# A change to a kernel

A Trainium2 kernel in raw Bass. Each change is traced through the code before it is run; then its result is given, and at the end why.

## The inputs

From the reference program:

~~~python
D_MODEL = 1024
BATCH = 1
SEQ = 4096
DEPTH = 1
N_META = 16
N_Q_HEADS = 8
N_KV_HEADS = 2
HEAD_DIM = 64
Q_GROUP = N_Q_HEADS // N_KV_HEADS
ATTN_DIM = N_Q_HEADS * HEAD_DIM
KV_DIM = N_KV_HEADS * HEAD_DIM
WINDOW = 128
BLK = 128
PAD = BLK - N_META
N_BUCKETS = 32
MAX_DISTANCE = 128
CONV_CH = D_MODEL // 2
CONV_W = 3
IN_PROJ = ATTN_DIM + 2 * KV_DIM + 3 * CONV_CH
MIX_DIM = ATTN_DIM + CONV_CH
SPLITS = (ATTN_DIM, ATTN_DIM + KV_DIM, ATTN_DIM + 2 * KV_DIM,
          ATTN_DIM + 2 * KV_DIM + CONV_CH, ATTN_DIM + 2 * KV_DIM + 2 * CONV_CH)
N_GROUPS = 4
EXPERTS_PER_GROUP = 8
N_EXPERTS = N_GROUPS * EXPERTS_PER_GROUP
TOP_K = 2
D_EXPERT = D_MODEL // 2
MOE_BLK = 128
EPS = 1e-6
NEG_INF = -1e30
kernel_name = 'hymba_swa_sink_shortconv_hier_moe'
_drawn_inputs = setup_inputs
def setup_inputs(seed: int = 0) -> dict:
    key = jax.random.key(seed)
    ks = jax.random.split(key, 20)
    f32 = jnp.float32
    def nrm(k, shape, scale):
        return jax.random.normal(k, shape, f32) * scale
    def gain(k, shape):
        return 1.0 + 0.02 * jax.random.normal(k, shape, f32)
    return {
        'x': nrm(ks[0], (BATCH, SEQ, D_MODEL), 1.0),
        'meta_tokens': nrm(ks[1], (N_META, D_MODEL), 1.0),
        'rel_bias': nrm(ks[2], (N_BUCKETS, N_Q_HEADS), 0.2),
        'mix_norm_g': gain(ks[3], (DEPTH, D_MODEL)),
        'w_in': nrm(ks[4], (DEPTH, D_MODEL, IN_PROJ), D_MODEL ** -0.5),
        'q_norm_g': gain(ks[5], (DEPTH, HEAD_DIM)),
        'k_norm_g': gain(ks[6], (DEPTH, HEAD_DIM)),
        'attn_sinks': nrm(ks[7], (DEPTH, N_Q_HEADS), 0.5),
        'conv_w': nrm(ks[8], (DEPTH, CONV_W, CONV_CH), CONV_W ** -0.5),
        'attn_out_norm_g': gain(ks[9], (DEPTH, ATTN_DIM)),
        'conv_out_norm_g': gain(ks[10], (DEPTH, CONV_CH)),
        'w_out': nrm(ks[11], (DEPTH, MIX_DIM, D_MODEL), MIX_DIM ** -0.5),
        'ffn_norm_g': gain(ks[12], (DEPTH, D_MODEL)),
        'w_group_router': nrm(ks[13], (DEPTH, D_MODEL, N_GROUPS), D_MODEL ** -0.5),
        'b_group_router': nrm(ks[14], (DEPTH, N_GROUPS), 0.01),
        'w_expert_router': nrm(ks[15], (DEPTH, D_MODEL, N_GROUPS, EXPERTS_PER_GROUP), D_MODEL ** -0.5),
        'b_expert_router': nrm(ks[16], (DEPTH, N_GROUPS, EXPERTS_PER_GROUP), 0.01),
        'w_gate': nrm(ks[17], (DEPTH, N_EXPERTS, D_MODEL, D_EXPERT), D_MODEL ** -0.5),
        'w_up': nrm(ks[18], (DEPTH, N_EXPERTS, D_MODEL, D_EXPERT), D_MODEL ** -0.5),
        'w_down': nrm(ks[19], (DEPTH, N_EXPERTS, D_EXPERT, D_MODEL), D_EXPERT ** -0.5),
    }
def setup_inputs(seed=0):
    import zlib
    import numpy as np
    out = dict(_drawn_inputs(seed))
    spreads = {}
    factors = {'q_norm_g': 2.948,
     'k_norm_g': 2.941,
     'attn_sinks': 64.0,
     'attn_out_norm_g': 11.251,
     'conv_out_norm_g': 10.965,
     'b_group_router': 25.205,
     'b_expert_router': 21.337,
     'ffn_norm_g': 6.099}
    for name, (base, spread) in spreads.items():
        noise = np.random.default_rng([zlib.crc32(name.encode()), seed]).standard_normal(out[name].shape)
        drawn = base * np.exp(spread * noise) if base else spread * noise
        out[name] = __import__('jax').numpy.asarray(drawn.astype(out[name].dtype))
    for name, factor in factors.items():
        out[name] = (out[name] * factor).astype(out[name].dtype)
    return out
~~~

## The kernel

This version passes the check below. Parts that the changes do not touch are left out, as marked.

~~~python
import math
from contextlib import ExitStack
import numpy as np
import concourse.bass as bass
from concourse import mybir
ALU = mybir.AluOpType
ACT = mybir.ActivationFunctionType
F32 = mybir.dt.float32
F32R = mybir.dt.float32r
F16 = mybir.dt.float16
BF16 = mybir.dt.bfloat16
I32 = mybir.dt.int32
AX = mybir.AxisListType.X
RMAX = bass.bass_isa.ReduceOp.max
P = 128
D = 1024
KD = D // P
# ... lines 18 to 20 left out
HEADS, KV, HD = 8, 2, 64
# ... lines 22 to 24 left out
O_K, O_B, O_C, O_H = 512, 768, 1280, 1792
BUCKETS = 32
GROUPS, PER_GROUP, E = 4, 8, 32
# ... lines 28 to 32 left out
XS = 256.0
# ... lines 34 to 37 left out
def constants():
# ... lines 39 to 49 left out
    half = BUCKETS // 2
# ... lines 51 to 57 left out
class Weights:
# ... lines 59 to 64 left out
    def half(self, which, k, c0, width):
# ... lines 66 to 68 left out
    def spare(self, n):
        return self.slots[:, KD, :].bitcast(F32)[:, 0:n]
class Signal:
    def __init__(self, sem, per=1, first=1):
        self.sem, self.per, self.first = sem, per, first
# ... lines 74 to 78 left out
def after(eng, signal, t, part=None):
    value = signal.at(t, part)
    if not isinstance(value, int) or value > 0:
        eng.wait_ge(signal.sem, value)
def hold(eng, passed):
    eng.sem_inc(passed, 1)
def build(nc, x, meta_tokens, rel_bias, mix_norm_g, w_in, q_norm_g, k_norm_g, attn_sinks, conv_w,
# ... lines 86 to 94 left out
    with ExitStack() as keep:
# ... lines 96 to 109 left out
        psA, psB, psC, psD, psE, psF, psG, psH = (
# ... lines 111 to 115 left out
def mixer(nc, ctx, env):
# ... lines 117 to 123 left out
    psA, psB, psC, psD, psE, psF, psG, psH = (env[f"ps{c}"] for c in "ABCDEFGH")
    def sb(name, shape, dt=F32):
        return ctx.enter_context(nc.sbuf_tensor(name, shape, dt))
    def sig(name, per=1, first=1):
        return Signal(ctx.enter_context(nc.semaphore(name)), per, first)
# ... lines 129 to 135 stand in the diff
    bias = sb("bias", [P, HEADS, 2 * P])
    sinks = sb("sinks", [P, HEADS])
    g_mix, g_out = sb("g_mix", [P, KD]), sb("g_out", [P, KD])
# ... lines 139 to 141 left out
    xt, xres = sb("xt", [P, D]), sb("xres", [P, D])
    xT_hi, xT_lo = sb("xT_hi", [P, KD, P], F16), sb("xT_lo", [P, KD, P], F16)
    dump = sb("dump", [P, D], BF16)
# ... lines 145 to 148 left out
    qT, kT = sb("qT", [P, HEADS * P], F32R), sb("kT", [P, 2, KV, 2 * P], F32R)
    vst, V = sb("vst", [P, KV, 2, HD], F16), sb("V", [P, 2, KV, 2, HD], F16)
    Cs, Bs, u = sb("Cs", [P, CC]), sb("Bs", [P, CC]), sb("u", [P, CC])
    um, yc = sb("um", [P, 2, CC]), sb("yc", [P, CC])
    prob = sb("prob", [P, HEADS, 2 * P])
    both_probT = w_in_split.spare(HEADS * 2 * P).bitcast(F16).rearrange("p (a h c q) -> p a h c q", a=2, h=HEADS, c=2)
    probT_hi, probT_lo = both_probT[:, 0], both_probT[:, 1]
# ... lines 156 to 162 stand in the diff
    both16 = sb("both16", [P, E], F16)
    running = sb("running", [P, E])
    rs = sb("rs", [P, 24])
    tok = sb("tok", [P, 1])
    slot = sb("slot", [P, 2], I32)
    entry = sb("entry", [P, 2, 2], I32)
# ... lines 169 to 171 left out
    ss_k, ln_k, r_k = stat[:, 36:38], stat[:, 38:40], stat[:, 40:42]
    soft = sb("soft", [P, 48])
    top, ntop, psum_, sink_d, sink_e, den = (soft[:, 8 * n:8 * n + 8] for n in range(6))
# ... lines 175 to 180 stand in the diff
    blank = sig("blank", 1, 0)
    xT_ps, xTh, xTl = sig("xT_ps", 2, 0), sig("xTh", 2, 0), sig("xTl", 2, 0)
    pq, pkv, pc, ph, pb = sig("pq"), sig("pkv", 1, 0), sig("pc", 1, 0), sig("ph", 1, 0), sig("pb")
    q_sq, q_ss, q_rs, q_n = sig("q_sq"), sig("q_ss"), sig("q_rs", 2), sig("q_n")
    q_hi, q_lo, kT_hi = sig("q_hi"), sig("q_lo"), sig("kT_hi", 1, 0)
    k_sq, k_ss, k_rs, k_n = sig("k_sq", 1, 0), sig("k_ss", 1, 0), sig("k_rs", 2, 0), sig("k_n", 2, 0)
    v_sq, v_cols, v_bound, v_rooted, v_scaled = (sig(n).sem for n in "v_sq v_cols v_bound v_rooted v_scaled".split())
    v_hi, v_st, v_prev, v_cur = sig("v_hi", 1, 0), sig("v_st", 1, 0), sig("v_prev"), sig("v_cur", 1, 0)
    qT_ps, kT_ps, qT_act, qT_dve, k_prev, kT_s = (
        sig("qT_ps", 2), sig("kT_ps", 1, 0), sig("qT_act"), sig("qT_dve"), sig("k_prev"), sig("kT_s", 1, 0))
    c_sb, u_s, u_out, um_in, b_sb = (
        sig("c_sb", 1, 0), sig("u_s", 1, 0), sig("u_out", 16, 0), sig("um_in", 32), sig("b_sb"))
    s_ps, s_sb, n_top, p_sb, sink_ds, sink_es = (
        sig("s_ps", 4), sig("s_sb", 8), sig("n_top", 4), sig("p_sb", 8), sig("sink_ds"), sig("sink_es"))
    pT_ps, pT_act, pT_dve, den_s = sig("pT_ps", 4), sig("pT_act", 4), sig("pT_dve", 4), sig("den_s", 3)
    o_ps, a_s, o_lo, a_rs, a_n = sig("o_ps"), sig("a_s", 3), sig("o_lo", 2), sig("a_rs", 3), sig("a_n")
    cv, c_rs, c_n = sig("cv", 6), sig("c_rs", 3), sig("c_n")
    mT_ps, mTh, mTl = sig("mT_ps", 2), sig("mTh", 2), sig("mTl", 2)
# ... lines 199 to 207 stand in the diff
    hot2_s, counted = sig("hot2_s"), sig("counted", 2)
    (small_in, g_in, cst_in, hot_in, dve_step, pool_step, spread, band_ps, band_sb, band_out, band_in, filled,
     zeroed) = (sig(n).sem for n in "small_in g_in cst_in hot_in dve_step pool_step spread band_ps band_sb "
                "band_out band_in filled zeroed".split())
    w_chunk = {n: [sig(f"w_{n}_{k}").sem for k in range(KD)] for n in ("in", "out")}
    l1_done, bound, all_bound, scaled, hi_done, lo_done = (
        {n: sig(f"{what}_{n}").sem for n in ("in", "out")} for what in
        ("l1_done", "bound", "all_bound", "scaled", "hi_done", "lo_done"))
    splits = {"in": w_in_split, "out": w_out_split}
# ... lines 217 to 219 left out
    sI = sb("sI", [P, 8], I32)
# ... lines 221 to 236 left out
    def _(sp):
# ... lines 238 to 240 left out
        def load_gains():
# ... lines 242 to 244 left out
            for half in range(2):
                sp.dma_start(gk[64 * half:64 * half + 64, 0:1], q_norm_g.rearrange("o d -> d o"), allow_slow_non_contiguous=True).then_inc(g_in, 16)
                sp.dma_start(gk[64 * half:64 * half + 64, 1:2], k_norm_g.rearrange("o d -> d o"), allow_slow_non_contiguous=True).then_inc(g_in, 16)
        def load_small():
            sp.dma_start(sinks[:], bcast(attn_sinks, HEADS)).then_inc(small_in, 16)
            sp.dma_start(b_rt[:, 0:GROUPS], bcast(b_group_router, GROUPS)).then_inc(small_in, 16)
            sp.dma_start(b_rt[:, GROUPS:], bcast(b_expert_router, E)).then_inc(small_in, 16)
            sp.dma_start(g_ffn[:], bcast(ffn_norm_g, D)).then_inc(small_in, 16)
            sp.dma_start(w_cv[:].rearrange("p a c -> p (a c)"), bcast(conv_w, 3 * CC)).then_inc(small_in, 16)
            for k in range(KD):
                sp.dma_start(w_rt[:, k, 0:GROUPS], w_group_router[0, k * P:(k + 1) * P, :]).then_inc(small_in, 16)
                sp.dma_start(w_rt[:, k, GROUPS:], w_expert_router[0, k * P:(k + 1) * P].rearrange(
                    "p g e -> p (g e)")).then_inc(small_in, 16)
# ... lines 258 to 300 left out
    def _(pe):
        def split_mm(ps, left, name, n, fresh=False, chunks=range(KD)):
            weights, width = splits[name], ps.shape[1]
            for k in chunks:
                if fresh:
                    part = 2 * k + 1 + int(n >= weights.cut)
                    pe.wait_ge(hi_done[name], part)
                    pe.wait_ge(lo_done[name], part)
                for j, (l, r) in enumerate(((0, 0), (0, 1), (1, 0))):
# ... lines 310 to 315 stand in the diff
            nc.tensor.matmul(banks[head][:, 0:BW], rbx[head // 4][0:BUCKETS + 1, head % 4 * P:(head % 4 + 1) * P], hot,
                             start=True, stop=True).then_inc(band_ps, 1)
        pe.wait_ge(cst_in, 16)
        xT, mT = (xT_hi, xT_lo), (mT_hi, mT_lo)
        def body(t):
            proj, attn, route = live(t + 1, 0), live(t, 1), live(t - 1, 1)
            full = proj and live(t + 1, 1)
            new_in, new_out = isinstance(t, int) and t == -1, isinstance(t, int) and t == 1
            if proj:
                if new_in:
                    pe.wait_ge(band_sb, HEADS)
                after(pe, xn_s, t + 1)
                after(pe, h_s, t - 1)
                after(pe, qT_act, t)
                after(pe, c_sb, t)
                for b, ps in enumerate((psE, psF)):
                    for c in range(4):
                        k = 4 * b + c
                        m = nc.tensor.transpose(ps[:, c * P:(c + 1) * P], xt[:, k * P:(k + 1) * P], ident)
                    m.then_inc(xT_ps.sem, 1)
# ... lines 336 to 351 stand in the diff
                            m = nc.tensor.matmul(ps[:, i * 256:(i + 1) * 256], qT[:, hd * P:(hd + 1) * P],
                                                 kT[:, half, hd // 4, :], start=(half == 0), stop=(half == 1 and not first))
                        if first:
                            m = nc.tensor.matmul(ps[:, i * 256:(i + 1) * 256], cst[0:1, C_ONE:C_ONE + P],
# ... lines 356 to 367 stand in the diff
                after(pe, xTl, t + 1)
            if full:
                after(pe, b_sb, t)
                split_mm(psG[:, :], xT, "in", 0).then_inc(pq.sem, 1)
            if attn:
                for j, ps in enumerate((psA, psB, psC, psD)):
# ... lines 374 to 376 left out
                        m = nc.tensor.transpose(ps[:, i * P:(i + 1) * P], prob[:, hd, c * P:(c + 1) * P], ident)
                    m.then_inc(pT_ps.sem, 1)
            if proj:
# ... lines 380 to 387 stand in the diff
                    m = nc.tensor.matmul(psG[:, 0:P], cst[:, C_ONE:C_ONE + P], w_sq[:, k, :], start=(k == 0), stop=(k == KD - 1))
                m.then_inc(v_cols, 1)
            if attn:
                after(pe, v_cur, t)
                for hd in range(HEADS):
                    after(pe, pT_dve, t, hd // 2 + 1)
                    kv, ps, at = hd // 4, (psE, psA)[hd // 4], hd % 4 * P
                    for c, half in ((0, 0), (0, 1), (1, 1), (1, 0)):
                        m = nc.tensor.matmul(ps[:, at:at + (P, HD)[half]], both_probT[:, half, hd, c, :],
# ... lines 397 to 404 stand in the diff
                after(pe, counted, t - 2)
                if proj:
                    after(pe, v_st, t + 1)
# ... lines 408 to 425 stand in the diff
                after(pe, pT_dve, t)
                after(pe, a_s, t)
                for n, ps in enumerate((psD, psE)):
                    split_mm(ps[:, :], mT, "out", n * 512, new_out).then_inc(h_ps.sem, 1)
            if full:
                after(pe, q_sq, t + 1)
                after(pe, q_n, t + 1)
                split_mm(psG[:, :], xT, "in", O_B).then_inc(pb.sem, 1)
            if proj:
# ... lines 435 to 438 left out
                for kv in range(KV):
                    m = nc.tensor.transpose(psH[:, kv * P:(kv + 1) * P], kn[:, kv, :, :].rearrange("p a d -> p (a d)"), ident)
                m.then_inc(kT_ps.sem, 1)
            if full:
# ... lines 443 to 458 stand in the diff
                    m.then_inc(hT_ps.sem, 1)
        schedule(pe, body)
    @block.scalar
    def _(act):
        s = nc.scalar
        def rstd(signal, t, ss, ln, r, width):
            s.activation(ln, ss, ACT.Ln, bias=eps, scale=1.0 / width).then_inc(signal.sem, 1)
            after(act, signal, t, signal.per - 1)
            s.activation(r, ln, ACT.Exp, scale=-0.5).then_inc(signal.sem, 1)
# ... lines 468 to 475 left out
        def split_hi(n):
            w = splits[n]
            act.wait_ge(scaled[n], 1)
            for k in range(KD):
                for part in range(2):
# ... lines 481 to 483 left out
                    s.activation(w.half(0, k, lo, hi - lo), w.raw(k, lo, hi), ACT.Copy,
                                 scale=g_of[n][:, k:k + 1]).then_inc(hi_done[n], 1)
                if n == "in":
# ... lines 487 to 489 left out
                    s.activation(w_sq[:, k, :], w.half(0, k, O_V, KV * HD), ACT.Square, scale=2.0 ** -15).then_inc(v_sq, 1)
        s.preload_act_table_set("natural_log_exp_and_others")
        act.wait_ge(cst_in, 16)
        def body(t):
            proj, attn, route = live(t + 1, 0), live(t, 1), live(t - 1, 1)
            full = proj and live(t + 1, 1)
            if proj:
                after(act, pb, t)
                after(act, ph, t)
                for b, ps in enumerate((psE, psF)):
                    after(act, xT_ps, t + 1, b + 1)
                    s.activation(xT_hi[:, 4 * b:4 * b + 4, :].rearrange("p k c -> p (k c)"), ps[:, :], ACT.Copy,
                                 scale=XS).then_inc(xTh.sem, 1)
# ... lines 503 to 514 left out
            if live(t + 2, 0):
# ... lines 516 to 521 left out
                s.activation(xt[:], xt[:], ACT.Copy, scale=r_x).then_inc(xn_s.sem, 1)
            if full:
                after(act, pq, t + 1)
                after(act, q_lo, t)
                s.activation(qsq[:], psG[:, :], ACT.Square, scale=inv_in).then_inc(q_sq.sem, 1)
            if attn:
                for b, ps in enumerate((psA, psB, psC, psD)):
                    after(act, pT_ps, t, b + 1)
                    after(act, o_ps, t - 1)
# ... lines 531 to 537 stand in the diff
                after(act, q_ss, t + 1)
                rstd(q_rs, t + 1, ss_q, ln_q, r_q, HD)
            if proj:
                after(act, pkv, t + 1)
                after(act, k_ss, t)
                s.activation(ksq[:], psH[:, 0:P], ACT.Square, scale=inv_in).then_inc(k_sq.sem, 1)
                if isinstance(t, int) and t == -1:
# ... lines 545 to 547 left out
                    s.activation(v_root, v_root, ACT.Exp, scale=0.5).then_inc(v_rooted, 1)
                    act.wait_ge(v_scaled, 5)
                after(act, v_cur, t)
                s.activation(vst[:, :, 0, :], psH[:, P:2 * P].rearrange("p (h d) -> p h d", h=KV), ACT.Copy,
                             scale=v_scale).then_inc(v_hi.sem, 1)
# ... lines 553 to 555 left out
            if full:
                after(act, q_n, t + 1)
                after(act, qT_ps, t)
                s.activation(q2[:, :, 0, :], qn[:].rearrange("p (h d) -> p h d", h=HEADS), ACT.Copy).then_inc(q_hi.sem, 1)
            if isinstance(t, int) and t == -1:
                bounds("out")
            if attn:
# ... lines 563 to 568 left out
                s.activation(yc[:], yc[:], ACT.Copy, scale=r_c).then_inc(c_n.sem, 1)
                after(act, a_s, t)
                s.activation(dump[:, 0:AD], a[:], ACT.Square, accum_out=ss_a).then_inc(a_rs.sem, 1)
                after(act, a_rs, t, 1)
                after(act, a_n, t - 1)
                rstd(a_rs, t, ss_a, ln1[1], r_a, AD)
# ... lines 575 to 581 stand in the diff
                after(act, u_s, t)
                s.activation(Cs[:], psF[:, :], ACT.Copy, scale=inv_in).then_inc(c_sb.sem, 1)
            if attn:
                after(act, h_ps, t - 1)
                for i, ps in enumerate((psA, psB)):
                    after(act, mT_ps, t, i + 1)
                    s.activation(mT_hi[:, 4 * i:4 * i + 4, :].rearrange("p k c -> p (k c)"), ps[:, :], ACT.Copy,
                                 scale=XS).then_inc(mTh.sem, 1)
                after(act, h_s, t)
# ... lines 591 to 593 left out
                rstd(h_rs, t, ss_h, ln1[3], r_h, D)
            if full:
                after(act, pb, t + 1)
                after(act, cv, t)
                if isinstance(t, int) and t == 0:
                    act.wait_ge(band_out, 16 * len(band_places))
                s.activation(Bs[:], psG[:, :], ACT.Copy, scale=inv_in).then_inc(b_sb.sem, 1)
                after(act, qT_ps, t + 1, 1)
# ... lines 602 to 610 stand in the diff
    @block.gpsimd
    def _(pool):
        g = nc.gpsimd
# ... lines 614 to 617 left out
        fill = xres[:].bitcast(I32).rearrange("p (r j w) -> p r j w", r=4, w=2)
        pool.iota(fill[:, :, :, 0], pattern=[[0, 4], [1, P]], base=SEQ, channel_multiplier=0).then_inc(pool_step, 1)
        pool.wait_ge(pool_step, 3)
        for part in range(2):
            pool.dma_start(table[part * E * CAP // 2:(part + 1) * E * CAP // 2].rearrange("(p r) w -> p (r w)", p=P),
                           fill.rearrange("p r j w -> p (r j w)")).then_inc(filled, 16)
        for c in range(2):
            pool.dma_start(hn_dram[SEQ:SEQ + P, c * CC:(c + 1) * CC], yc[:]).then_inc(zeroed, 16)
            pool.dma_start(out[SEQ:SEQ + P, c * CC:(c + 1) * CC], yc[:]).then_inc(zeroed, 16)
        pool.wait_ge(band_sb, HEADS)
# ... lines 628 to 640 stand in the diff
        def body(t):
            proj, attn, route = live(t + 1, 0), live(t, 1), live(t - 1, 1)
            if isinstance(t, int) and t == 1:
                pool.wait_ge(small_in, 16 * 21)
            if attn:
                after(pool, um_in, t)
                after(pool, u_s, t)
                after(pool, mT_ps, t - 1)
                g.tensor_tensor(yc[:], u[:], w_cv[:, 2, :], ALU.mult).then_inc(cv.sem, 1)
                g.tensor_tensor(um[:, 0, :], um[:, 0, :], w_cv[:, 1, :], ALU.mult).then_inc(cv.sem, 1)
                g.tensor_tensor(um[:, 1, :], um[:, 1, :], w_cv[:, 0, :], ALU.mult).then_inc(cv.sem, 1)
                after(pool, cv, t, 3)
                g.tensor_tensor(yc[:], yc[:], um[:, 0, :], ALU.add).then_inc(cv.sem, 1)
                after(pool, cv, t, 4)
                g.tensor_tensor(yc[:], yc[:], um[:, 1, :], ALU.add).then_inc(cv.sem, 1)
                after(pool, cv, t, 5)
                after(pool, b_sb, t)
                g.tensor_tensor(yc[:], yc[:], Bs[:], ALU.mult).then_inc(cv.sem, 1)
# ... lines 659 to 668 left out
            if route:
                after(pool, rt2, t - 1)
                hold(pool, pool_held)
                for n in range(2):
                    g.indirect_dma_start(table, bass.IndirectOffsetOnAxis(ap=slot[:, n:n + 1], axis=0),
                                         entry[:, n, :], None, bounds_check=E * CAP - 1).then_inc(listed.sem, 16)
# ... lines 675 to 677 left out
    def _(dve):
        v = nc.vector
        steps = [0]
        def set_up(ins):
            steps[0] += 1
            ins.then_inc(dve_step, 1)
            dve.wait_ge(dve_step, steps[0])
# ... lines 685 to 701 left out
        def scale_of_values():
            dve.wait_ge(v_cols, 1)
            v.tensor_reduce(v_max, psG[:, 0:P], AX, ALU.max).then_inc(v_bound, 1)
# ... lines 705 to 707 left out
            v.tensor_scalar(sI[:, 4:5], v_root.bitcast(I32), 0x7F800000, None, ALU.bitwise_and).then_inc(v_scaled, 1)
            dve.wait_ge(v_scaled, 1)
            v.tensor_scalar(sI[:, 5:6], sI[:, 4:5], float(30 << 23), None, ALU.max).then_inc(v_scaled, 1)
            dve.wait_ge(v_scaled, 2)
            v.tensor_scalar(v_scale.bitcast(I32), sI[:, 5:6], -1.0, float(239 << 23), ALU.mult, ALU.add).then_inc(v_scaled, 1)
            v.tensor_scalar(inv_v.bitcast(I32), sI[:, 5:6], float(1 << 23), None, ALU.add).then_inc(v_scaled, 1)
# ... lines 714 to 719 stand in the diff
            dve.wait_ge(l1_done[n], KD)
# ... lines 721 to 727 stand in the diff
            set_up(v.tensor_scalar(inverse.bitcast(I32), sI[:, 2 + c:3 + c], float(-(22 << 23)), None, ALU.add))
            v.tensor_scalar(g_of[n][:], g_of[n][:], power, None, ALU.mult).then_inc(scaled[n], 1)
            dve.wait_ge(scaled[n], 1)
            for k in range(KD):
                for part in range(2):
                    lo, hi = w.cols(part)
                    dve.wait_ge(hi_done[n], 2 * k + part + 1)
                    v.scalar_tensor_tensor(w.half(1, k, lo, hi - lo), w.raw(k, lo, hi), g_of[n][:, k:k + 1],
                                           w.half(0, k, lo, hi - lo), ALU.mult, ALU.subtract).then_inc(lo_done[n], 1)
        def body(t):
            proj, attn, route = live(t + 1, 0), live(t, 1), live(t - 1, 1)
            full = proj and live(t + 1, 1)
            def lo_half(out, ps, hi, signal):
                v.scalar_tensor_tensor(out.rearrange("p k c -> p (k c)"), ps[:, :], XS,
                                       hi.rearrange("p k c -> p (k c)"), ALU.mult, ALU.subtract).then_inc(signal.sem, 1)
            if proj:
                after(dve, pb, t)
                after(dve, ph, t)
                for b, ps in enumerate((psE, psF)):
                    after(dve, xTh, t + 1, b + 1)
                    lo_half(xT_lo[:, 4 * b:4 * b + 4, :], ps, xT_hi[:, 4 * b:4 * b + 4, :], xTl)
            if isinstance(t, int) and t == -1:
                dve.wait_ge(g_in, 16 * 7)
                set_up(v.scalar_tensor_tensor(g_qk[:, 0:1], gk[:, 0:1], HD ** -0.5, gk[:, 1:2], ALU.mult, ALU.mult))
            if isinstance(t, int) and t in (-1, 0):
# ... lines 753 to 759 stand in the diff
                after(dve, den_s, t - 1)
                for j, ps in enumerate((psA, psB, psC, psD)):
                    after(dve, s_ps, t, j + 1)
                    hold(dve, dve_held)
                    for i in range(2):
                        hd = 2 * j + i
                        v.tensor_tensor_reduce(prob[:, hd, :], ps[:, i * 256:(i + 1) * 256], bias[:, hd, :], 1.0,
                                               sinks[:, hd:hd + 1], ALU.add, ALU.max,
                                               top[:, hd:hd + 1]).then_inc(s_sb.sem, 1)
                    after(dve, s_sb, t, 2 * j + 2)
                    v.tensor_scalar(ntop[:, 2 * j:2 * j + 2], top[:, 2 * j:2 * j + 2], -1.0, None,
                                    ALU.mult).then_inc(n_top.sem, 1)
                after(dve, n_top, t)
                v.tensor_tensor(sink_d, sinks[:], ntop, ALU.add).then_inc(sink_ds.sem, 1)
            if route:
                n1 = [0]
                def step(ins):
                    n1[0] += 1
                    ins.then_inc(rt1.sem, 1)
                    after(dve, rt1, t - 1, n1[0])
# ... lines 780 to 786 stand in the diff
                step(v.tensor_reduce(m4, cand[:, 0:GROUPS], AX, ALU.max))
                step(v.tensor_scalar(oh4[:], w4, m4, None, ALU.is_equal))
                step(v.tensor_scalar(pen4[:], oh4[:], -NEG, NEG, ALU.mult, ALU.add))
                step(v.tensor_tensor(lm[:].rearrange("p (g e) -> p g e", g=GROUPS),
                                     lgb[:, GROUPS:].rearrange("p (g e) -> p g e", g=GROUPS),
                                     pen4[:].unsqueeze(2).to_broadcast([P, GROUPS, PER_GROUP]), ALU.add))
                step(v.tensor_reduce(v1, lm[:], AX, ALU.max))
                step(v.scalar_tensor_tensor(cand[:], lm[:], v1, w32, ALU.is_equal, ALU.mult))
                step(v.tensor_reduce(m1, cand[:], AX, ALU.max))
                step(v.tensor_scalar(hot1[:], w32, m1, None, ALU.is_equal))
# ... lines 797 to 805 left out
            if attn:
                for b, ps in enumerate((psA, psB, psC, psD)):
                    after(dve, pT_act, t, b + 1)
                    v.scalar_tensor_tensor(probT_lo[:, 2 * b:2 * b + 2].rearrange("p a c q -> p (a c q)"), ps[:, :], PS,
                                           probT_hi[:, 2 * b:2 * b + 2].rearrange("p a c q -> p (a c q)"),
                                           ALU.mult, ALU.subtract).then_inc(pT_dve.sem, 1)
                after(dve, sink_es, t)
                after(dve, p_sb, t)
                v.tensor_tensor(den, psum_, sink_e, ALU.add).then_inc(den_s.sem, 1)
# ... lines 815 to 817 left out
                v.tensor_scalar(den, den, inv_v, None, ALU.mult).then_inc(den_s.sem, 1)
            if full:
# ... lines 820 to 824 left out
                v.tensor_reduce(ss_q, qsq[:].rearrange("p (h d) -> p h d", h=HEADS), AX, ALU.add).then_inc(q_ss.sem, 1)
                after(dve, q_rs, t + 1)
                v.scalar_tensor_tensor(qn[:].rearrange("p (h d) -> p h d", h=HEADS),
                                       psG[:, :].rearrange("p (h d) -> p h d", h=HEADS), inv_in,
                                       r_q.unsqueeze(2).to_broadcast([P, HEADS, HD]),
                                       ALU.mult, ALU.mult).then_inc(q_n.sem, 1)
            if proj:
                after(dve, k_sq, t + 1)
                after(dve, k_rs, t)
                v.tensor_reduce(ss_k, ksq[:].rearrange("p (h d) -> p h d", h=KV), AX, ALU.add).then_inc(k_ss.sem, 1)
# ... lines 835 to 837 left out
                v.scalar_tensor_tensor(vst[:, :, 1, :], psH[:, P:2 * P].rearrange("p (h d) -> p h d", h=KV), v_scale,
                                       vst[:, :, 0, :], ALU.mult, ALU.subtract).then_inc(v_st.sem, 1)
            if attn:
# ... lines 841 to 844 left out
                for kv, ps in enumerate((psE, psA)):
# ... lines 846 to 848 left out
                    v.tensor_tensor(a_heads[:, 4 * kv:4 * kv + 4, :], o[:, :, 0, :], a_heads[:, 4 * kv:4 * kv + 4, :],
                                    ALU.add).then_inc(a_s.sem, 1)
                after(dve, a_s, t, 2)
                v.tensor_tensor(a_heads, a_heads, den.unsqueeze(2).to_broadcast([P, HEADS, HD]), ALU.mult).then_inc(a_s.sem, 1)
            if proj:
                after(dve, k_rs, t + 1)
                after(dve, kT_ps, t)
                for copy in range(2):
                    v.scalar_tensor_tensor(kn[:, :, copy, :],
                                           psH[:, 0:P].rearrange("p (h d) -> p h d", h=KV), inv_in,
                                           r_k.unsqueeze(2).to_broadcast([P, KV, HD]),
                                           ALU.mult, ALU.mult).then_inc(k_n.sem, 1)
            if full:
                after(dve, q_hi, t + 1)
                after(dve, qT_ps, t)
                v.tensor_tensor(q2[:, :, 1, :], qn[:].rearrange("p (h d) -> p h d", h=HEADS),
                                q2[:, :, 0, :].bitcast(F32), ALU.subtract).then_inc(q_lo.sem, 1)
            if route:
# ... lines 867 to 882 left out
                v.tensor_tensor_reduce(cand[:], hot1[:], rank[:], 1.0, 0.0, ALU.mult, ALU.add, rs[:, 16:17]).then_inc(rt2.sem, 1)
                v.tensor_tensor_reduce(lm[:], hot2[:], rank[:], 1.0, 0.0, ALU.mult, ALU.add, rs[:, 17:18]).then_inc(rt2.sem, 1)
                n2[0] += 2
                after(dve, rt2, t - 1, n2[0])
                v.tensor_tensor(running[:], running[:], psH[:, 416:448], ALU.add).then_inc(counted.sem, 1)
# ... lines 888 to 897 left out
            if proj:
# ... lines 899 to 902 left out
                v.scalar_tensor_tensor(u[:], psC[:, :], inv_in, Cs[:], ALU.mult, ALU.mult).then_inc(u_s.sem, 1)
            if attn:
                after(dve, xres_in, t)
                after(dve, rows_out, t - 1)
                for n, ps in enumerate((psD, psE)):
                    after(dve, h_ps, t, n + 1)
                    c = slice(n * 512, (n + 1) * 512)
                    v.scalar_tensor_tensor(h[:, c], ps[:, :], inv_out, xres[:, c], ALU.mult, ALU.add).then_inc(h_s.sem, 1)
# ... lines 911 to 913 left out
                v.scalar_tensor_tensor(hn[:], h[:], r_h, g_ffn[:], ALU.mult, ALU.mult).then_inc(hn_s.sem, 1)
            if full:
                after(dve, k_prev, t + 1)
            if proj:
                after(dve, kT_ps, t + 1)
                keys, (k_hi, k_lo) = psH[:, 0:2 * P].rearrange("p (h k) -> p h k", h=KV), (kT[:, n, :, P:] for n in range(2))
                v.tensor_scalar(k_hi, keys, g_qk[:, 0:1], None, ALU.mult).then_inc(kT_hi.sem, 1)
                after(dve, kT_hi, t + 1)
                v.scalar_tensor_tensor(k_lo, keys, g_qk[:, 0:1], k_hi.bitcast(F32), ALU.mult, ALU.subtract
                                       ).then_inc(kT_s.sem, 1)
            if full:
# ... lines 925 to 933 stand in the diff
        def step(ins):
            steps[0] += 1
            ins.then_inc(last, 1)
            dve.wait_ge(last, steps[0])
        nb, ping, pong = hot1, hot2, rank
        counts = slice(0, E)
        step(v.tensor_tensor(nb[:], running[:], cst[:, C_SLOT:C_SLOT + E], ALU.subtract))
        step(v.tensor_scalar(blocks_of[:, counts], nb[:], float(P - 1), None, ALU.add))
        step(v.tensor_scalar(blocks_of[:, E:], blocks_of[:, counts], 7, None, ALU.arith_shift_right))
# ... lines 943 to 953 left out
def experts(nc, ctx, env):
    out, table, hn_dram, cst, ident, blocks_of, raw, raw_in, load_expert = (env[n] for n in (
        "out table hn_dram cst ident blocks_of raw raw_in load_expert").split())
    psA, psB, psC, psD, psE, psF, psG = (env[f"ps{c}"] for c in "ABCDEFG")
    def sb(name, shape, dt=F32):
        return ctx.enter_context(nc.sbuf_tensor(name, shape, dt))
# ... lines 960 to 977 left out
    def walk(eng, block, before=None):
# ... lines 979 to 1005 left out
    def _(pool):
# ... lines 1007 to 1010 left out
        def scatter(b):
# ... lines 1012 to 1014 left out
            pool.indirect_dma_start(out, bass.IndirectOffsetOnAxis(ap=slots[:, 3, 0:1], axis=0), y[:], None,
                                    compute_op=ALU.add, bounds_check=SEQ + P - 1).then_inc(added, 16)
# ... lines 1017 to 1050 left out
    def _(pe):
        def split_mm(ps, l_k, left, right, r_k, fresh, name=None, e=0):
            for n, k in enumerate(l_k):
                if fresh:
                    pe.wait_ge(hi_s[name], e * 8 + r_k[n] + 1)
                    pe.wait_ge(lo_s[name], e * 8 + r_k[n] + 1)
                for j, (l, r) in enumerate(((left[0], right[0]), (left[0], right[1]), (left[1], right[0]))):
                    m = nc.tensor.matmul(ps[:, :], l[:, k, :], r[:, r_k[n], :], start=(n == 0 and j == 0),
                                         stop=(n == len(l_k) - 1 and j == 2))
            return m
# ... lines 1061 to 1101 left out
        pe.wait_ge(hi_s["down"], 8 * E)
        pe.wait_ge(lo_s["down"], 8 * E)
# ... lines 1104 to 1132 left out
    def _(act):
        s = nc.scalar
        def split(n, e):
            act.wait_ge(raw_in[n], 16 * (e + 1))
            for k in range(8):
                s.activation(hi[n][:, k, :], raw[n][:, k, :], ACT.Copy).then_inc(hi_s[n], 1)
        def copy_y(b):
# ... lines 1140 to 1142 left out
            s.activation(y[:, 0:512], psF[:, :], ACT.Copy, scale=gate_of).then_inc(y_act, 1)
        def silu(b):
# ... lines 1145 to 1147 left out
            s.activation(gated[:], psA[:, :], ACT.Silu).then_inc(silu_s, 1)
        def turn(b):
            act.wait_ge(aT_ps, b)
            act.wait_ge(y_ps, 2 * b + 2)
            s.activation(aT_hi[:].rearrange("p k c -> p (k c)"), psE[:, :], ACT.Copy).then_inc(aT_hi_s, 1)
        def turn_x(b):
            if not (isinstance(b, int) and b == 0):
                act.wait_ge(up_ps, b)
            for h, ps in enumerate((psC, psD)):
                act.wait_ge(xgT_ps, 2 * b + h + 1)
                s.activation(gT_hi[:, 4 * h:4 * h + 4, :].rearrange("p k c -> p (k c)"), ps[:, :],
                             ACT.Copy).then_inc(xgT_hi, 1)
# ... lines 1160 to 1162 left out
    def _(dve):
        v = nc.vector
        def split(n, e):
            dve.wait_ge(raw_in[n], 16 * (e + 1))
            for k in range(8):
                dve.wait_ge(hi_s[n], e * 8 + k + 1)
                v.tensor_tensor(lo[n][:, k, :], raw[n][:, k, :], hi[n][:, k, :].bitcast(F32),
                                ALU.subtract).then_inc(lo_s[n], 1)
        def copy_y(b):
# ... lines 1172 to 1174 left out
            v.tensor_scalar(y[:, 512:], psG[:, :], gate_of, None, ALU.mult).then_inc(y_dve, 1)
        def product(b):
# ... lines 1177 to 1180 left out
            v.tensor_tensor(act_rows[:], psB[:, :], gated[:], ALU.mult).then_inc(act_s, 1)
        def turn(b):
            dve.wait_ge(aT_hi_s, b)
            v.tensor_tensor(aT_lo[:].rearrange("p k c -> p (k c)"), psE[:, :],
                            aT_hi[:].rearrange("p k c -> p (k c)").bitcast(F32), ALU.subtract).then_inc(aT_lo_s, 1)
        def turn_x(b):
            for h, ps in enumerate((psC, psD)):
                dve.wait_ge(xgT_hi, 2 * b + h + 1)
                v.tensor_tensor(gT_lo[:, 4 * h:4 * h + 4, :].rearrange("p k c -> p (k c)"), ps[:, :],
                                gT_hi[:, 4 * h:4 * h + 4, :].rearrange("p k c -> p (k c)").bitcast(F32),
                                ALU.subtract).then_inc(xgT_lo, 1)
# ... lines 1192 to 1213 left out
~~~

## The check

Each version is built for the chip and then run in the instruction-level simulator with its race detector on. The run must end, and the outputs must be finite and agree with the reference within bounds. A version can fail by a data race, a semaphore race, a deadlock, NaN or inf, wrong values, a read of memory that it has not written, or a refusal by the build. The simulator fills memory that was never written with NaN and refuses most reads of bytes that still belong to an earlier tile. The race detector takes semaphore waits and drains, with what follows from them, as order. Queue order serves between TensorE's matmuls and transposes, except in the row-tile case below; on another engine it does not order a compute instruction's write after an earlier compute instruction's read, whatever the distance. It also counts as data races, when nothing orders them, two engines on one PSUM bank and 32-partition quadrant, reads included; two matmuls from different row tiles of one tiling mode into one bank and quadrant; and two Pool instructions in which different Q7 cores both read or both write the same 16 partitions, the cores being counted from each operand's start partition. A wait on an engine's compute instruction covers its earlier compute instructions. Most reads of SBUF or PSUM bytes last written under another tensor's name are refused, padding included.

## Change 1, to the kernel above

~~~diff
--- before.py
+++ after.py
@@ -129,7 +129,9 @@
     wo_all = sb("wo_all", [P, KD + 1, 2 * D], F16)
     w_in_split, w_out_split = Weights(wi_all, IN, O_C), Weights(wo_all, D, 512)
     w_rt = sb("w_rt", [P, KD, GROUPS + E])
-    b_rt = sb("b_rt", [P, GROUPS + E])
+    RT = GROUPS + E
+    b_rt, w_rt16 = sb("b_rt", [P, RT]), sb("w_rt16", [P, KD, 2, RT], F16)
+    rt_stat = sb("rt_stat", [P, 8])
     tri16, one16 = sb("tri16", [P, P], F16), sb("one16", [P, P], F16)
     g_ffn = sb("g_ffn", [P, D])
     w_cv = sb("w_cv", [P, 3, CC])
@@ -156,7 +158,8 @@
     a = sb("a", [P, AD])
     mT_hi, mT_lo = sb("mT_hi", [P, KD, P], F16), sb("mT_lo", [P, KD, P], F16)
     h, hn = sb("h", [P, D]), sb("hn", [P, D])
-    hnT = w_out_split.spare(KD * P).rearrange("p (k c) -> p k c", k=KD)
+    both_hnT = w_out_split.spare(KD * P).bitcast(F16).rearrange("p (a k c) -> p a k c", a=2, k=KD)
+    hnT_hi, hnT_lo = both_hnT[:, 0], both_hnT[:, 1]
     lgb, lm, cand = sb("lgb", [P, GROUPS + E]), sb("lm", [P, E]), sb("cand", [P, E])
     oh4, pen4 = sb("oh4", [P, GROUPS]), sb("pen4", [P, GROUPS])
     hot1, hot2, rank = sb("hot1", [P, E]), sb("hot2", [P, E]), sb("rank", [P, E])
@@ -175,6 +178,7 @@
     eps = cst[:, C_EPS:C_EPS + 1]
     v_stat = sb("v_stat", [P, 4])
     v_max, v_root, v_scale, inv_v = (v_stat[:, n:n + 1] for n in range(4))
+    hn_scale, inv_rt = rt_stat[:, 4:5], rt_stat[:, 7:8]
     w_sq = h[:].rearrange("p (k c) -> p k c", k=KD)
     O_V = O_K + KV * HD
     x_in, x_rs, xn_s = sig("x_in", 16, 0), sig("x_rs", 3, 0), sig("xn_s", 1, 0)
@@ -199,9 +203,9 @@
     xres_in, h_ps, h_s, h_rs, hn_s = (
         sig("xres_in", 16), sig("h_ps", 2), sig("h_s", 2), sig("h_rs", 3), sig("hn_s"))
     rows_out = sig("rows_out", 32)
-    hT_ps, hT_act, hT_dve = sig("hT_ps", 2), sig("hT_act"), sig("hT_dve")
+    hT_ps, hT_act, hT_dve = sig("hT_ps", 2), sig("hT_act", 2), sig("hT_dve", 2)
     lg_ps, cnt_ps = sig("lg_ps"), sig("cnt_ps")
-    R1, R2 = 18, 10
+    R1, R2 = 19, 10
     rt1, rt2, rt_e = sig("rt1", R1), sig("rt2", R2), sig("rt_e", 2)
     listed = sig("listed", 32)
     dve_held, pool_held = sig("dve_held").sem, sig("pool_held").sem
@@ -310,6 +314,12 @@
                     m = nc.tensor.matmul(ps, left[l][:, k, :], weights.half(r, k, n, width),
                                          start=(k == 0 and j == 0), stop=(k == KD - 1 and j == 2))
             return m
+        def first_projection():
+            for k in range(KD):
+                for signal, ps, n in ((pkv, psH[:, 0:256], O_K), (pc, psF[:, :], O_C), (ph, psC[:, :], O_H)):
+                    m = split_mm(ps, xT, "in", n, True, (k,))
+                    if k == KD - 1:
+                        m.then_inc(signal.sem, 1)
         pe.wait_ge(hot_in, 32)
         for head in range(HEADS):
             pe.wait_ge(spread, 2 + head // 4)
@@ -336,16 +346,12 @@
             if attn:
                 after(pe, qT_act, t)
                 after(pe, kT_s, t)
-                after(pe, hT_act, t - 1)
                 for j, ps in enumerate((psA, psB, psC, psD)):
                     first = isinstance(t, int) and t == 1
                     if j == 1:
-                        after(pe, hT_dve, t - 1)
-                    if j == 2:
-                        after(pe, u_s, t)
                         after(pe, qT_dve, t)
-                    if j == 3:
-                        after(pe, h_s, t - 1)
+                    if j >= 2:
+                        after(pe, hT_dve, t - 1, j - 1)
                     for i in range(2):
                         hd = 2 * j + i
                         for half in range(2):
@@ -356,12 +362,12 @@
                                                  pad_mask, start=False, stop=True)
                     m.then_inc(s_ps.sem, 1)
             if route:
-                if isinstance(t, int) and t == 2:
-                    pe.wait_ge(small_in, 16 * 21)
-                after(pe, hT_act, t - 1)
                 after(pe, hT_dve, t - 1)
                 for k in range(KD):
-                    m = nc.tensor.matmul(psH[:, 448:484], hnT[:, k, :], w_rt[:, k, :], start=(k == 0), stop=(k == KD - 1))
+                    for half in ((0, 1) if k < KD - 1 else (1, 0)):
+                        m = nc.tensor.matmul(psH[:, 256:256 + (2 - half) * RT], both_hnT[:, half, k, :],
+                                             w_rt16[:, k, 0:2 - half, :].rearrange("p a n -> p (a n)"),
+                                             start=(k == 0 and half == 0), stop=(k == KD - 1 and half == 0))
                 m.then_inc(lg_ps.sem, 1)
             if proj:
                 after(pe, xTh, t + 1)
@@ -380,8 +386,11 @@
                 after(pe, k_n, t)
                 after(pe, v_st, t)
                 after(pe, kT_s, t)
-                after(pe, rt1, t - 1, 1)
-                split_mm(psH[:, 0:256], xT, "in", O_K, new_in).then_inc(pkv.sem, 1)
+                after(pe, rt1, t - 1, 2)
+                if new_in:
+                    first_projection()
+                else:
+                    split_mm(psH[:, 0:256], xT, "in", O_K).then_inc(pkv.sem, 1)
             if new_in:
                 for k in range(KD):
                     pe.wait_ge(v_sq, k + 1)
@@ -397,8 +406,8 @@
                                              V[:, c, kv, 0:2 - half, :].rearrange("p a d -> p (a d)"),
                                              start=(c == 0 and half == 0), stop=(c == 1 and half == 0))
                 m.then_inc(o_ps.sem, 1)
-            if proj:
-                split_mm(psF[:, :], xT, "in", O_C, new_in).then_inc(pc.sem, 1)
+            if full:
+                split_mm(psF[:, :], xT, "in", O_C).then_inc(pc.sem, 1)
             if route:
                 after(pe, rt1, t - 1)
                 after(pe, rt2, t - 2)
@@ -408,18 +417,18 @@
                     after(pe, k_n, t + 1)
                 nc.tensor.matmul(psH[:, 384:416], tri16[:], both16[:], start=True, stop=True)
                 nc.tensor.matmul(psH[:, 416:448], one16[:], both16[:], start=True, stop=True).then_inc(cnt_ps.sem, 1)
-            if proj:
+            if full:
                 if attn:
                     after(pe, pT_dve, t)
-                split_mm(psC[:, :], xT, "in", O_H, new_in, range(KD // 2))
+                split_mm(psC[:, :], xT, "in", O_H, False, range(KD // 2))
             if attn:
                 for i, (src, ready, ps) in enumerate(((a, a_n, psA), (yc, c_n, psB))):
                     after(pe, ready, t)
                     for c in range(4):
                         m = nc.tensor.transpose(ps[:, c * P:(c + 1) * P], src[:, c * P:(c + 1) * P], ident)
                     m.then_inc(mT_ps.sem, 1)
-            if proj:
-                split_mm(psC[:, :], xT, "in", O_H, new_in, range(KD // 2, KD)).then_inc(ph.sem, 1)
+            if full:
+                split_mm(psC[:, :], xT, "in", O_H, False, range(KD // 2, KD)).then_inc(ph.sem, 1)
             if attn:
                 after(pe, mTh, t)
                 after(pe, mTl, t)
@@ -443,16 +452,18 @@
                 after(pe, c_sb, t + 1)
                 after(pe, q_hi, t + 1)
                 after(pe, q_lo, t + 1)
-                for b, ps in enumerate((psF, psC)):
-                    if b:
-                        after(pe, u_s, t + 1)
+                if attn:
+                    after(pe, mTl, t)
+                for b, ps in enumerate((psF, psB)):
                     for c in range(4):
                         m = nc.tensor.transpose(ps[:, c * P:(c + 1) * P],
                                                 q2[:, 4 * b + c, :, :].rearrange("p a d -> p (a d)").bitcast(F32), ident)
                     m.then_inc(qT_ps.sem, 1)
             if attn:
                 after(pe, hn_s, t)
-                for b, ps in enumerate((psA, psB)):
+                if proj:
+                    after(pe, u_s, t + 1)
+                for b, ps in enumerate((psC, psD)):
                     for c in range(4):
                         k = 4 * b + c
                         m = nc.tensor.transpose(ps[:, c * P:(c + 1) * P], hn[:, k * P:(k + 1) * P], ident)
@@ -531,7 +542,7 @@
                     s.activation(probT_hi[:, 2 * b:2 * b + 2].rearrange("p a c q -> p (a c q)"), ps[:, :],
                                  ACT.Copy, scale=PS).then_inc(pT_act.sem, 1)
             if route:
-                after(act, rt1, t - 1, 3)
+                after(act, rt1, t - 1, 4)
                 s.activation(rs[:, 20:24], lgb[:, 0:GROUPS], ACT.Exp, bias=rs[:, 1:2],
                              accum_out=rs[:, 2:3]).then_inc(rt_e.sem, 1)
             if full:
@@ -575,7 +586,7 @@
                 after(act, a_rs, t)
                 s.activation(a[:], a[:], ACT.Copy, scale=r_a).then_inc(a_n.sem, 1)
             if route:
-                after(act, rt1, t - 1, 17)
+                after(act, rt1, t - 1, 18)
                 s.activation(rs[:, 12:13], rs[:, 11:12], ACT.Exp).then_inc(rt_e.sem, 1)
             if proj:
                 after(act, pc, t + 1)
@@ -602,9 +613,11 @@
                 after(act, s_ps, t)
                 s.activation(qT[:, 0:4 * P], psF[:, :], ACT.Copy).then_inc(qT_act.sem, 1)
             if attn:
-                after(act, hT_ps, t, 1)
                 after(act, lg_ps, t - 1)
-                s.activation(hnT[:, 0:4, :].rearrange("p k c -> p (k c)"), psA[:, :], ACT.Copy).then_inc(hT_act.sem, 1)
+                for b, ps in enumerate((psC, psD)):
+                    after(act, hT_ps, t, b + 1)
+                    s.activation(hnT_hi[:, 4 * b:4 * b + 4, :].rearrange("p k c -> p (k c)"), ps[:, :], ACT.Copy,
+                                 scale=hn_scale).then_inc(hT_act.sem, 1)
             if isinstance(t, int) and t == -2:
                 bounds("in")
         schedule(act, body)
@@ -628,13 +641,15 @@
         for place, head, n in band_places:
             pool.dma_start(band_dram[:, head * BW:(head + n) * BW], place[:, 0:n * BW]).then_inc(band_out, 16)
         def all_partitions(n):
-            pool.wait_ge(bound[n], 1)
+            pool.wait_ge(bound[n], 2 if n == "out" else 1)
             w = which_of[n]
             pool.partition_all_reduce(scale_w[:, 2 + w:3 + w], scale_w[:, w:w + 1], P, RMAX).then_inc(all_bound[n], 1)
         all_partitions("in")
         pool.wait_ge(band_out, 16 * len(band_places))
         pool.dma_start(bias[:], bass.AP(band_dram.tensor, band_dram.offset + P - 1,
                                         [[HEADS * BW - 1, P], [BW, HEADS], [1, 2 * P]])).then_inc(band_in, 16)
+        pool.wait_ge(bound["out"], 1)
+        pool.partition_all_reduce(rt_stat[:, 2:3], rt_stat[:, 0:1], P, RMAX).then_inc(all_bound["out"], 1)
         all_partitions("out")
         pool.wait_ge(zeroed, 64)
         pool.wait_ge(band_in, 16)
@@ -714,6 +729,28 @@
             dve.wait_ge(v_scaled, 4)
             v.tensor_scalar(inv_v, inv_v, inv_in, None, ALU.mult).then_inc(v_scaled, 1)
             dve.wait_ge(v_scaled, 5)
+        def scales_of_router():
+            dve.wait_ge(small_in, 16 * 21)
+            flat = w_rt[:].rearrange("p k n -> p (k n)")
+            for n, (values, width) in enumerate(((flat, KD * RT), (g_ffn[:], D))):
+                negative = h[:, 0:width]
+                set_up(v.tensor_scalar(negative, values, -1.0, None, ALU.mult))
+                set_up(v.tensor_reduce(rt_stat[:, 4 + n:5 + n], values, AX, ALU.max))
+                set_up(v.tensor_reduce(rt_stat[:, 6 + n:7 + n], negative, AX, ALU.max))
+            set_up(v.tensor_tensor(rt_stat[:, 0:2], rt_stat[:, 4:6], rt_stat[:, 6:8], ALU.max))
+            v.tensor_copy(rt_stat[:, 3:4], rt_stat[:, 1:2]).then_inc(bound["out"], 1)
+            dve.wait_ge(bound["out"], 1)
+            dve.wait_ge(all_bound["out"], 1)
+            set_up(v.tensor_scalar(sI[:, 0:2], rt_stat[:, 2:4].bitcast(I32), 0x7F800000, None, ALU.bitwise_and))
+            set_up(v.tensor_scalar(sI[:, 2:4], sI[:, 0:2], float(30 << 23), None, ALU.max))
+            w_scale = rt_stat[:, 5:6]
+            set_up(v.tensor_scalar(w_scale.bitcast(I32), sI[:, 2:3], -1.0, float(268 << 23), ALU.mult, ALU.add))
+            set_up(v.tensor_scalar(hn_scale.bitcast(I32), sI[:, 3:4], -1.0, float(263 << 23), ALU.mult, ALU.add))
+            set_up(v.tensor_scalar(rt_stat[:, 6:7].bitcast(I32), sI[:, 2:3], float(-(14 << 23)), None, ALU.add))
+            set_up(v.tensor_scalar(inv_rt.bitcast(I32), sI[:, 3:4], float(-(9 << 23)), None, ALU.add))
+            set_up(v.tensor_scalar(inv_rt, inv_rt, rt_stat[:, 6:7], None, ALU.mult))
+            set_up(v.tensor_scalar(w_rt16[:, :, 0, :], w_rt[:], w_scale, None, ALU.mult))
+            set_up(v.scalar_tensor_tensor(w_rt16[:, :, 1, :], w_rt[:], w_scale, w_rt16[:, :, 0, :], ALU.mult, ALU.subtract))
         def split_lo(n):
             w, c = splits[n], which_of[n]
             mine, inverse, power = (scale_w[:, q + c:q + c + 1] for q in (0, 4, 6))
@@ -721,7 +758,7 @@
             set_up(v.tensor_tensor(l1[:, c, 0:KD], l1[:, c, 0:KD], g_of[n][:], ALU.mult))
             set_up(v.tensor_scalar(l1[:, c, KD:], l1[:, c, 0:KD], -1.0, None, ALU.mult))
             v.tensor_reduce(mine, l1[:, c, :], AX, ALU.max).then_inc(bound[n], 1)
-            dve.wait_ge(all_bound[n], 1)
+            dve.wait_ge(all_bound[n], 2 if n == "out" else 1)
             set_up(v.tensor_scalar(sI[:, c:c + 1], scale_w[:, 2 + c:3 + c].bitcast(I32), 0x7F800000, None, ALU.bitwise_and))
             set_up(v.tensor_scalar(sI[:, 2 + c:3 + c], sI[:, c:c + 1], float(30 << 23), None, ALU.max))
             set_up(v.tensor_scalar(power.bitcast(I32), sI[:, 2 + c:3 + c], -1.0, float(268 << 23), ALU.mult, ALU.add))
@@ -753,7 +790,6 @@
                 split_lo("in" if t == -1 else "out")
             if isinstance(t, int) and t == 1:
                 dve.wait_ge(band_in, 16)
-                dve.wait_ge(small_in, 16 * 21)
             if attn:
                 after(dve, pT_ps, t - 1)
                 after(dve, sink_es, t - 1)
@@ -780,7 +816,8 @@
                 w4, w32 = cst[:, C_W4:C_W4 + GROUPS], cst[:, C_W32:C_W32 + E]
                 gm, ngm, m4, v1, m1, v2, m2 = (rs[:, c:c + 1] for c in (0, 1, 3, 4, 5, 6, 7))
                 after(dve, lg_ps, t - 1)
-                step(v.tensor_tensor(lgb[:], psH[:, 448:484], b_rt[:], ALU.add))
+                step(v.scalar_tensor_tensor(lgb[:], psH[:, 256 + RT:256 + 2 * RT], inv_rt, b_rt[:], ALU.mult, ALU.add))
+                step(v.scalar_tensor_tensor(lgb[:], psH[:, 256:256 + RT], inv_rt, lgb[:], ALU.mult, ALU.add))
                 step(v.tensor_reduce(gm, lgb[:, 0:GROUPS], AX, ALU.max))
                 step(v.tensor_scalar(ngm, gm, -1.0, None, ALU.mult))
                 step(v.scalar_tensor_tensor(cand[:, 0:GROUPS], lgb[:, 0:GROUPS], gm, w4, ALU.is_equal, ALU.mult))
@@ -925,9 +962,13 @@
                 after(dve, qT_ps, t + 1)
                 v.tensor_copy(qT[:, 4 * P:], psC[:, :]).then_inc(qT_dve.sem, 1)
             if attn:
-                after(dve, hT_ps, t, 2)
-                after(dve, lg_ps, t - 1)
-                v.tensor_copy(hnT[:, 4:8, :].rearrange("p k c -> p (k c)"), psB[:, :]).then_inc(hT_dve.sem, 1)
+                for b, ps in enumerate((psC, psD)):
+                    after(dve, hT_act, t, b + 1)
+                    v.scalar_tensor_tensor(hnT_lo[:, 4 * b:4 * b + 4, :].rearrange("p k c -> p (k c)"), ps[:, :], hn_scale,
+                                           hnT_hi[:, 4 * b:4 * b + 4, :].rearrange("p k c -> p (k c)"),
+                                           ALU.mult, ALU.subtract).then_inc(hT_dve.sem, 1)
+            if isinstance(t, int) and t == -1:
+                scales_of_router()
         schedule(dve, body)
         steps = [0]
         last = sig("last").sem
~~~

### Trace

1. Hunks in order.
- SBUF: adds `w_rt16` ([P, 8, 2, 36] F16) and `rt_stat`. `hnT` becomes F16 `hnT_hi`/`hnT_lo` in the same spare bytes. `hn_scale` and `inv_rt` are columns 4 and 7 of `rt_stat`.
- Signals: `hT_act` and `hT_dve` now count 2 per tile; R1 goes from 18 to 19.
- PE: `first_projection` interleaves psH, psF, psC over k. Score waits are altered. Router logits go to psH columns 256:328. `rt1` part 1 becomes 2. The O_C and O_H projections are kept for `full` only. The qT transposes go to (psF, psB). The hn transposes go to (psC, psD), after `u_s` of t+1.
- ACT: `rt1` parts 3 and 17 become 4 and 18; `hnT_hi` is made from psC and psD.
- Pool: one more all-reduce, and `bound["out"]` is waited at 2.
- DVE: `scales_of_router`, `all_bound["out"]` at 2, a two-step `lgb`, `hnT_lo` from psC and psD, and the router scales at the end of t == -1.

2. Storage. `spare(KD * P)` is 1024 fp32 words, which is 2048 F16, and a=2, k=8, c=128 uses exactly 2048. `w_rt16` adds 8*2*36*2 = 1152 bytes and `rt_stat` 32. Growth is small.

3. Does `first_projection` (t = -1) break a group or wait wrongly? At k=0 the three groups start in three different banks, so no `start` clears another's bits. `part` is 1 for O_K = 512 and 2 for O_C = 1280 (the cut) and O_H = 1792, at 2*k more each. ACT's and DVE's loops produce k by part ascending, which matches. The `split_mm` slice keeps start at k == 0 and stop at k == 7. psF was last read by `xT_lo`, and PE passes `after(pe, xTl, t + 1)` first. This holds.

4. Router scales. Could the `h` scratch collide with `w_sq`, which aliases `h`? PE reads `w_sq` for the `v_cols` matmuls, and `scale_of_values` waits `v_cols`; its call site is in left-out lines. DVE writes rt_stat[:, 4:8] and [:, 0:2] one `set_up` at a time, then column 3, incrementing `bound["out"]` to 1. Pool waits 1, reduces column 0 into column 2, and `all_bound["out"]` is 1. At t = 0 `split_lo("out")` makes `bound` 2 and Pool's `all_partitions` waits 2. Column 3 needs no reduction, because `g_ffn` is broadcast to every partition.

5. Could that be a cycle? Pool reaches the new wait after `band_out`, which depends on earlier `band_sb` work. DVE needs `small_in` at 16*21 at the end of t = -1: 5 loads plus 16 router loads are 21. Where SP calls `load_small` is left out, so nothing is concluded from it.

6. Exponents. With Eh = exponent bits of the gain maximum, `hn_scale` has (263<<23) - Eh and its inverse factor Eh - (9<<23); their biased sum is 254, product 1. For w, 268 and -14 also sum to 254. `inv_rt` is the product of both inverses. The scale arithmetic is consistent.

7. Logits. For k = 0, half 0 writes columns 256:328 with start; half 1 writes 256:292. For k = 7 the order is (1, 0), and half 0 stops the whole 72. The low-weight product is at 292:328 = `256 + RT : 256 + 2 * RT`, as DVE reads. Column 328 is below 384, where the counts begin. `rt1` has one extra step, so the reads of psH end at part 2, and the part numbers 4 and 18 are the old 3 and 17 shifted. This is coherent, including `after(pe, rt1, t - 1, 2)` before psH is restarted.

8. Score banks. For j = 2 the wait on `u_s` of t is gone. `qT_dve` of t, waited at j = 1, comes after the `u_s` instruction on DVE, so it covers that read. For j = 2 and 3, `hT_dve` parts 1 and 2 cover the low-half reads of psC and psD, and those follow ACT's high-half reads through `hT_act`. psB was read for `mTl`, and PE waits `mTl` before writing qT into psB.

9. Does each reader of the moved qT transposes follow them? PE now writes heads 0-3 into psF and heads 4-7 into psB:
`for b, ps in enumerate((psF, psB)):`
ACT copies `qT[:, 0:4 * P]` from psF, correct. DVE's line stands as unchanged context in the last hunk:
`v.tensor_copy(qT[:, 4 * P:], psC[:, :]).then_inc(qT_dve.sem, 1)`
It still reads psC, and no printed consumer takes psB's transposed queries. So heads 4-7 get whatever psC holds.

10. First trips by hand. The first `full` trip is t = 0. There psC holds the O_H projection for tile 1, already read for `u`. DVE waits `qT_ps` of 1 and copies that projection as queries: finite, written bytes, wrong values. At t = 0 `attn` is false, so PE does not write psC again until t = 1's scores at j = 2, after `qT_dve`. No race on this trip.

11. At t = 1 both `full` and `attn` hold. PE writes qT to psF and psB, then waits `hn_s` of 1 and `u_s` of 2, then transposes hn into psC. DVE's order is `u_s`, `h_s`, `hn_s`, `kT_hi`, `kT_s`, then the copy of psC. Both of PE's waits name DVE instructions earlier than the copy. Nothing makes PE wait for `qT_dve` of t + 1 before `nc.tensor.transpose(ps[:, c * P:(c + 1) * P], hn[...])` into psC. In the other direction, DVE's wait is `qT_ps`, raised by PE before the hn transposes. The write and the read are unordered.

12. A second pair there: ACT reads psC for `hnT_hi` after `hT_ps`, part 1, and `lg_ps`; DVE's `tensor_copy` of psC is not ordered with it either. The Trainium skill's page on PSUM counts any two engines on one bank and quadrant as a collision, reads included, so this is a second conflict on the same bank. DVE's own `hnT_lo` read follows `hT_act` and is fine.

13. Weighing. The stale source `psC` causes both wrong queries for heads 4-7 from t = 0 and an unordered PE write against a DVE read from t = 1. The wrong values only show when outputs are compared at the end; the race detector meets the psC conflict within the run at t = 1, on any schedule, since no wait relates the two. The forecast is a data race on psC.

Verdict before the run: it fails with a data race (chance of passing: 2 in 100).

### Result

The version failed with a data race.

~~~text
PsumBankConflict: PSUM bank conflict (core 0): DVE READ(psC) and the earlier PE WRITE(psC) both use PSUM bank 2, partitions 0-31, and nothing orders them: the earlier instruction is PE instruction #506 and engine DVE is only synchronized with PE instructions through #502.
Prior Instruction I-901 :  PE Matmult out=[dt.float32@psC_set+384:[[512, 128], [1, 128]]] in=[dt.float32@cst_set:[[456, 128], [1, 128]], dt.float32@hn_set+384:[[1024, 128], [1, 128]]] start_tensor_calc=True stop_tensor_calc=True is_transpose=True tile_size=(128, 128) tile_position=(0, 0)  update:S[hT_ps]++1
Current Instruction I-3466 : DVE TensorCopy wait:S[qT_ps]>=4 out=[dt.float32r@qT_set+512:[[1024, 128], [1, 512]]] in=[dt.float32@psC_set:[[512, 128], [1, 512]]]  update:S[qT_dve]++1
~~~

## Trying a fix

Steps 9 and 11 found it: I-3466 is DVE's `qT_dve` copy from psC, synchronized only through PE #502 by `qT_ps`; PE #506, I-901, is the fourth `hn` transpose into psC. The copy must read psB, where PE now puts heads 4-7; a wait would keep wrong queries.

~~~diff
--- before.py
+++ after.py
@@ -961,5 +961,5 @@
             if full:
                 after(dve, qT_ps, t + 1)
-                v.tensor_copy(qT[:, 4 * P:], psC[:, :]).then_inc(qT_dve.sem, 1)
+                v.tensor_copy(qT[:, 4 * P:], psB[:, :]).then_inc(qT_dve.sem, 1)
             if attn:
                 for b, ps in enumerate((psC, psD)):
~~~

`qT_ps` orders the psB copy after its transposes, and the next scores enter psB only after `qT_dve`. The `hn` transposes use psC and psD, so DVE's copy no longer meets them, and ACT's `hnT_hi` read of psC loses its second conflict too. No count or space changes. The remaining risk is a hidden fault in the router scales or left-out lines; the printed waits and exponents look consistent, so a pass is likely. Chance of passing: 91 in 100.

The patched version passed the check.

The run confirms that the change works once DVE's copy reads psB; the patched version was not run on a chip. The patch cures the fault: PE's write and the copy now share a bank that `qT_ps` and `qT_dve` already order. It adds no wait and gives up no part of the change. The printed lines show no other reader left behind. The conflict with ACT's `hnT_hi` read was never reported on its own.

## Why change 1 failed

The rule that decides is in the message and on the Trainium skill's PSUM page: two engines that use one bank and quadrant at once collide, so the pair needs an order. Before the change the queries went to psC and the `hn` transposes to `(psA, psB)`, so no `hn` write met the copy. A chip would be harmed too, by possible collisions and certainly by wrong queries for heads 4 to 7, which the code alone shows (not run).

The trace in hindsight. The forecast of a data race on psC was right, and steps 9 and 11 decide it. The recounts hold: 21 small loads, exponents summing to 254, logit columns 256:328, 1152 bytes for `w_rt16`. The patched version has neither the wrong queries of step 10 nor the conflict of step 12. Its pass also settles, for the checker, the doubt in step 5 over where `load_small` is called and the left-out call site of `scale_of_values` in step 4. The start at t = 0 in step 10 rests on the left-out `live`.

To carry over. When a change moves a producer's output to another PSUM bank, find every reader of the old bank, those in unchanged context lines included. Then check whether another engine has a new read or write of the freed bank that is not ordered with each of them.
